# A change to a kernel

A Trainium2 kernel in raw Bass. Each change is traced through the code before it is run; then its result is given, and at the end why.

## The inputs

From the reference program:

~~~python
D_MODEL = 1024
BATCH = 1
SEQ = 512
DEPTH = 2
SWA_Q_HEADS = 8
SWA_KV_HEADS = 2
SWA_HEAD_DIM = 64
WINDOW = 128
ROT_DIM = SWA_HEAD_DIM // 4
ROPE_THETA = 500000.0
GDN_HEADS = 4
GDN_HEAD_DIM = 128
CONV_K = 4
GDN_CHUNK = 64
RET_HEADS = 4
RET_QK_DIM = 256
RET_V_DIM = 512
RET_CHUNK = 128
XPOS_THETA = 10000.0
N_GROUPS = 4
EXPERTS_PER_GROUP = 8
N_EXPERTS = N_GROUPS * EXPERTS_PER_GROUP
TOP_K = 2
D_EXPERT = 512
MOE_BLOCK = 128
EPS = 1e-6
SWA_Q_W = SWA_Q_HEADS * SWA_HEAD_DIM
SWA_KV_W = SWA_KV_HEADS * SWA_HEAD_DIM
GDN_W = GDN_HEADS * GDN_HEAD_DIM
EVEN_SPLITS = (SWA_Q_W, SWA_KV_W, SWA_KV_W, 3 * GDN_W, GDN_W, GDN_HEADS, GDN_HEADS)
EVEN_IN = SWA_Q_W + 2 * SWA_KV_W + 4 * GDN_W + 2 * GDN_HEADS
EVEN_MIX = SWA_Q_W + GDN_W
RET_QK_W = RET_HEADS * RET_QK_DIM
RET_V_W = RET_HEADS * RET_V_DIM
ODD_SPLITS = (RET_QK_W, RET_QK_W, RET_V_W, RET_V_W)
ODD_IN = 2 * RET_QK_W + 2 * RET_V_W
ODD_MIX = RET_V_W
kernel_name = 'hybrid_swa_gdn_retention_hmoe'
def setup_inputs(seed: int = 0) -> dict:
    key = jax.random.key(seed)
    ks = jax.random.split(key, 24)
    f32 = jnp.float32
    n_even = (DEPTH + 1) // 2
    n_odd = DEPTH // 2
    def normal(k, shape, scale):
        return jax.random.normal(k, shape, f32) * scale
    def gain(k, shape):
        return 1.0 + 0.02 * jax.random.normal(k, shape, f32)
    dt = jnp.exp(jax.random.uniform(ks[5], (n_even, GDN_HEADS), f32, np.log(1e-3), np.log(1e-1)))
    return {
        'x': normal(ks[0], (BATCH, SEQ, D_MODEL), 1.0),
        'ln_mix_even': gain(ks[1], (n_even, D_MODEL)),
        'w_in_even': normal(ks[2], (n_even, D_MODEL, EVEN_IN), D_MODEL ** -0.5),
        'conv_w_even': normal(ks[3], (n_even, CONV_K, 3 * GDN_W), CONV_K ** -0.5),
        'a_log_even': jnp.log(jax.random.uniform(ks[4], (n_even, GDN_HEADS), f32, 1.0, 16.0)),
        'dt_bias_even': dt + jnp.log(-jnp.expm1(-dt)),
        'q_gain_even': gain(ks[6], (n_even, SWA_HEAD_DIM)),
        'k_gain_even': gain(ks[7], (n_even, SWA_HEAD_DIM)),
        'sinks_even': normal(ks[8], (n_even, SWA_Q_HEADS), 1.0),
        'gdn_gain_even': gain(ks[9], (n_even, GDN_HEAD_DIM)),
        'w_out_even': normal(ks[10], (n_even, EVEN_MIX, D_MODEL), EVEN_MIX ** -0.5),
        'ln_mix_odd': gain(ks[11], (n_odd, D_MODEL)),
        'w_in_odd': normal(ks[12], (n_odd, D_MODEL, ODD_IN), D_MODEL ** -0.5),
        'w_out_odd': normal(ks[13], (n_odd, ODD_MIX, D_MODEL), ODD_MIX ** -0.5),
        'ln_ffn': gain(ks[14], (DEPTH, D_MODEL)),
        'w_router_group': normal(ks[15], (DEPTH, D_MODEL, N_GROUPS), D_MODEL ** -0.5),
        'b_router_group': normal(ks[16], (DEPTH, N_GROUPS), 0.01),
        'w_router_expert': normal(ks[17], (DEPTH, D_MODEL, N_EXPERTS), D_MODEL ** -0.5),
        'b_router_expert': normal(ks[18], (DEPTH, N_EXPERTS), 0.01),
        'w_gate': normal(ks[19], (DEPTH, N_EXPERTS, D_MODEL, D_EXPERT), D_MODEL ** -0.5),
        'w_up': normal(ks[20], (DEPTH, N_EXPERTS, D_MODEL, D_EXPERT), D_MODEL ** -0.5),
        'w_down': normal(ks[21], (DEPTH, N_EXPERTS, D_EXPERT, D_MODEL), D_EXPERT ** -0.5),
    }
def setup_inputs(seed=0):
    import zlib
    import numpy as np
    out = dict(_drawn_inputs(seed))
    spreads = {}
    factors = {'k_gain_even': 2.751}
    for name, (base, spread) in spreads.items():
        noise = np.random.default_rng([zlib.crc32(name.encode()), seed]).standard_normal(out[name].shape)
        drawn = base * np.exp(spread * noise) if base else spread * noise
        out[name] = jnp.asarray(drawn.astype(out[name].dtype))
    for name, factor in factors.items():
        out[name] = (out[name] * factor).astype(out[name].dtype)
    return out
~~~

## The kernel

This version passes the check below. Parts that the changes do not touch are left out, as marked.

~~~python
from contextlib import ExitStack
import numpy as np
import concourse.bass as bass
from concourse import mybir
F32 = mybir.dt.float32
F32R = mybir.dt.float32r
I32 = mybir.dt.int32
ALU = mybir.AluOpType
ACT = mybir.ActivationFunctionType
AX = mybir.AxisListType.X
P = 128
D = 1024
SEQ = 512
NT = SEQ // P
KT = D // P
EPS = 1e-6
BIG = 1e30
RING = 6
SLOT = 4096
AH, AKV, ADH = 8, 2, 64
AQK = AH + AKV
GH, GD, CONV, CH = 4, 128, 4, 128
LEVELS = 7
HB = CH // 2
RH, RQ, RV = 4, 256, 512
NG, EPG, NE, DE = 4, 8, 32, 512
# ... lines 27 to 47 left out
    half = ADH // 8
# ... lines 49 to 64 left out
def columns(tables):
    at, n = {}, 0
    for name, a in tables.items():
        at[name] = (n, n + a.shape[1])
        n += a.shape[1]
    return at, n
def program(nc, x, ln_mix_even, w_in_even, conv_w_even, a_log_even, dt_bias_even, q_gain_even, k_gain_even,
            sinks_even, gdn_gain_even, w_out_even, ln_mix_odd, w_in_odd, w_out_odd, ln_ffn,
            w_router_group, b_router_group, w_router_expert, b_router_expert, w_gate, w_up, w_down,
            const_even, const_odd, out, upto=4):
# ... lines 75 to 81 stand in the diff
            return ctx.enter_context(nc.sbuf_tensor(name, shape, dt))
        def sem(name):
            return ctx.enter_context(nc.semaphore(name))
        def sb_twin(name, shape):
            at = -(-nc.sbuf_base // 32) * 32
            t = sb(name, shape)
            return t, nc.alloc_sbuf_tensor_at(name + "_r", shape, F32R, offset=at)
        ring, ring_r = sb_twin("ring", [P, RING, SLOT])
        X = sb("X", [P, NT, D])
# ... lines 91 to 97 stand in the diff
        WR = sb("WR", [P, KT, NR])
        br = sb("br", [P, NR])
        gcol = sb("gcol", [P, 2, KT])
# ... lines 101 to 104 left out
        PB = [ctx.enter_context(nc.psum_tensor(f"bank{i}", [P, 512], F32)) for i in range(8)]
# ... lines 106 to 108 left out
        ident, ones = const("ident"), const("ones")
        HTU = ring_r[:, 1, :].rearrange("p (k n) -> p k n", k=KT)
        HTU0 = ring_r[:, 4, :].rearrange("p (k n) -> p k n", k=KT)
        WU0 = ring_r[:, 5, :]
        WU = [ring_r[:, 5, :], ring_r[:, 0, :]]
# ... lines 114 to 126 left out
        def slot_of(c):
            return ring[:, c % RING, :]
# ... lines 129 to 134 left out
        c_q = len(chunks)
# ... lines 136 to 148 left out
        c_moe = [len(chunks)]
# ... lines 150 to 160 left out
        odd_order = [("qk", 0)]
        for h in range(RH):
            odd_order += [("v", h), ("z", h)] + ([("qk", h + 1)] if h < RH - 1 else []) + [("out", h)]
        odd_at = {}
        RAW = RING // 2
# ... lines 166 to 170 left out
        c_moe.append(len(chunks))
        for i in range(NE // 2):
            chunks += [[None]] * 6
# ... lines 174 to 181 stand in the diff
        ss_done, rstd_done, xn_done, tr_done, tr_out_a, tr_out_d = (sem(s) for s in (
            "ss_done", "rstd_done", "xn_done", "tr_done", "tr_out_a", "tr_out_d"))
        act_step, dve_step, pool_step = sem("act_step"), sem("dve_step"), sem("pool_step")
        S = {}
        def sg(name):
            if name not in S:
                S[name] = sem(name)
            return S[name]
        class Steps:
            def __init__(self, eng, s):
                self.eng, self.sem, self.n = eng, s, 0
            def __call__(self, ins):
                ins.then_inc(self.sem, 1)
                self.n += 1
            def wait(self):
                self.eng.wait_ge(self.sem, self.n)
            def then(self, ins):
                self(ins)
                self.wait()
# ... lines 201 to 210 stand in the diff
            for t in range(NT):
                square_act(act, ph, t)
# ... lines 213 to 226 stand in the diff
                    pool.wait_ge(*(moe_wait(0, "routed", 1) if ph == 2 else (xn_done, NT * (ph // 2 + 1))))
# ... lines 228 to 266 stand in the diff
        qk_gain, sink_b, alog_b, dtb_b, gdn_gain = prm[:, 0:640], prm[:, 640:648], prm[:, 648:652], prm[:, 652:656], prm[:, 656:784]
        smalls = s_(400)
# ... lines 269 to 287 left out
        G_STAGES = dict(g_by_dve=("g_pre", "g_one", "g_gates", "g_left"), g_by_act=("g_exp", "g_ln"))
        def g_stage(name):
# ... lines 290 to 296 stand in the diff
            return c_q, WUQ, slice((i - 2) * SLOT // 4, (i - 1) * SLOT // 4)
        def split_kvq_act(act, i):
# ... lines 299 to 309 stand in the diff
            if n >= 4 * GH:
                return
            h, i = n // 4, n % 4
            c = gdn_at[h]
            act.wait_ge(w_landed[c % RING], landed(c))
# ... lines 315 to 318 left out
            act.copy(gdn_part(WU0, n), gdn_part(slot_of(c), n)).then_inc(sg("e_upper"), 1)
        def split_gdn_pool(pool, n):
            c = gdn_at[n // 4]
            pool.wait_ge(sg("e_upper"), E_GDN + n + 1)
            pool.tensor_tensor(gdn_part(ring_r[:, c % RING, :], n), gdn_part(slot_of(c), n), gdn_part(WU0, n).bitcast(F32), ALU.subtract).then_inc(sg("e_lower"), 1)
        def oute_part(i):
            return c_oute + i // 4, slice(i % 4 * SLOT // 4, (i % 4 + 1) * SLOT // 4)
        def split_oute_act(act, i):
            c, a = oute_part(i)
            act.wait_ge(sg("d_z"), GH)
            act.wait_ge(w_landed[c % RING], landed(c))
            act.copy(ring_r[:, 4 + i // 4, a], slot_of(c)[:, a]).then_inc(sg("e_upper"), 1)
# ... lines 331 to 347 stand in the diff
            pe.wait_ge(sg("a_proj_out"), 8)
            for n in range(5):
# ... lines 350 to 352 left out
            for t in range(NT):
# ... lines 354 to 358 left out
                pe.transpose(PB[6][:, t * P:(t + 1) * P], QKv[:, t, 512:640], ident).then_inc(sg("a_qt"), 1)
# ... lines 360 to 395 left out
        def attn_act(act, step):
# ... lines 397 to 425 left out
            for t in range(NT):
# ... lines 427 to 433 left out
                for hp in range(4):
                    act.wait_ge(sg("a_pt"), 4 * t + hp + 1)
                    o = PT[:, 2 * hp:2 * hp + 2, w]
                    act.copy(o, PB[4 + hp % 2][:, :].rearrange("p (h n) -> p h n", h=2)[:, :, w]).then_inc(sg("a_pt_out"), 1)
# ... lines 438 to 441 left out
        def attn_pool(pool, step):
            pool.wait_ge(sg("a_sums"), 1)
            step.then(pool.tensor_scalar(a_rs, a_ss, 1.0 / ADH, EPS, ALU.mult, ALU.add))
# ... lines 445 to 450 stand in the diff
            step.then(dve.tensor_tensor(gv(g_raw), A1[:, :, 768:772], bh(dtb_b), ALU.add))
            step.then(dve.tensor_scalar(g_val, g_raw, -1.0, None, ALU.mult))
# ... lines 453 to 455 left out
            dve.tensor_scalar(g_e, g_e, 1.0, None, ALU.add).then_inc(sg("g_by_dve"), 1)
# ... lines 457 to 467 left out
            dve.tensor_reduce(a_ss.rearrange("p (t h) -> p t h", t=NT), sq_tmp.rearrange("p t (h d) -> p t h d", d=ADH), AX, ALU.add).then_inc(sg("a_sums"), 1)
# ... lines 469 to 498 left out
            for t in range(NT):
# ... lines 500 to 518 left out
                dve.tensor_tensor(XN[:, t, 0:512].rearrange("p (h d) -> p h d", h=AH), PB[6][:, :].rearrange("p (h d) -> p h d", h=AH),
                                  a_rec[:, :, None].to_broadcast([P, AH, ADH]), ALU.mult).then_inc(sg("a_y"), 1)
# ... lines 521 to 527 left out
        def g_left_bank(eng, n):
            eng.wait_ge(*((sg("d_zs"), n // 4 + 1) if n % 4 == 3 else (sg("d_x"), 3 * (n // 4) + n % 4 + 1)))
        def gproj_pe(pe, n):
            if n >= 4 * GH:
# ... lines 532 to 538 stand in the diff
                mm = split_mm(pe, g_bank(n)[:, :], [a[:, k, :] for a in w], (HTU0[:, k, :], HT_r[:, k, :]), k == 0, k == KT - 1)
            mm.then_inc(sg("d_z" if s == 3 else "d_proj"), 1)
        def gproj_act(act, n):
# ... lines 542 to 544 left out
            if s < 3:
# ... lines 546 to 550 left out
                act.copy(xc[:, s, 3:515], g_bank(n)[:, :]).then_inc(sg("d_x"), 1)
# ... lines 552 to 607 left out
        def sq(bank, r, t, n=0):
            return bank[r, (n * NT + t) * HB:(n * NT + t + 1) * HB]
        def gdn_pe(pe):
# ... lines 611 to 639 left out
            def kk(h):
# ... lines 641 to 734 left out
        def gdn_act(act, step):
# ... lines 736 to 749 left out
            def scaled(h):
# ... lines 751 to 754 left out
                for t in range(NT):
# ... lines 756 to 760 left out
                    last = act.activation(H.vb[:, t, :], vT[:, t * P:(t + 1) * P], ACT.Copy, scale=vb_scale[:, b])
# ... lines 762 to 783 left out
            def out_squares(h):
                H = heads[h]
                act.wait_ge(sg("d_o_out"), nth(h, NT - 1, NT))
                for t in range(NT):
                    last = act.activation(H.e_dec[:, t, :], H.og[:, t, :], ACT.Square, accum_out=H.o_ss[:, t:t + 1])
# ... lines 789 to 838 left out
        def gdn_dve(dve, step):
# ... lines 840 to 864 left out
                dve.tensor_tensor(ring_r[:, c % RING, a], slot_of(c)[:, a], ring_r[:, 4 + i // 4, a].bitcast(F32), ALU.subtract).then_inc(sg("e_lower"), 1)
# ... lines 866 to 871 left out
            def products(h):
# ... lines 873 to 875 left out
                def within(b):
                    kk = (H.A, H.B)[b][:, :].rearrange("p (t s n) -> p t s n", t=2, s=2)
                    for r in HALVES:
                        step(dve.tensor_tensor(H.Ec[r, 2 * b:2 * b + 2, :], kk[r, :, 1, r], H.e_dec[r, 2 * b:2 * b + 2, r], ALU.mult))
                def across(b):
                    kk = (H.A, H.B)[b][:, :].rearrange("p (t s n) -> p t s n", t=2, s=2)
# ... lines 882 to 987 left out
        def oute_pe(pe):
            pe.wait_ge(sg("d_y"), GH)
# ... lines 990 to 996 left out
            for n in range(8):
# ... lines 998 to 1001 left out
                router_pe(pe, 0, n)
                for g in range(2):
# ... lines 1004 to 1010 stand in the diff
            router_pe(pe, 0, 8)
        def oute_act(act):
            for n in range(8):
                t, g = n // 2, n % 2
                act.wait_ge(sg("m_tr"), n + 1)
                act.copy(YTU[:, 4 * g:4 * g + 4, t * P:(t + 1) * P], PB[n % 4][:, :].rearrange("p (k q) -> p k q", k=4)).then_inc(sg("m_tr_a"), 1)
        def oute_dve(dve):
            for n in range(8):
                t, g = n // 2, n % 2
                at = (slice(None), slice(4 * g, 4 * g + 4), slice(t * P, (t + 1) * P))
                dve.wait_ge(sg("m_tr_a"), n + 1)
                dve.tensor_tensor(YTL[at], PB[n % 4][:, :].rearrange("p (k q) -> p k q", k=4), YTU[at].bitcast(F32), ALU.subtract).then_inc(sg("m_tr_d"), 1)
            router_gain(dve, 0)
            for n in range(8):
# ... lines 1025 to 1027 left out
                dve.tensor_tensor(xs, xs, PB[4 + n % 2][:, :], ALU.add).then_inc(resid, 1)
# ... lines 1029 to 1031 left out
        PAIRS = NE // 2
# ... lines 1033 to 1069 left out
        def moe_wait(l, name, value):
            if by := route_of(name):
                return sg(by), l * len(ROUTE[by]) + ROUTE[by].index(name) + value
            return moe_sem(l, name), value + l * PER_LAYER.get(name, 0)
# ... lines 1074 to 1152 left out
            dve.tensor_tensor(WR[:, :, :], WR[:, :, :], gcol[:, l, :, None].to_broadcast([P, KT, NR]), ALU.mult).then_inc(moe_sem(l, "gain"), 1)
# ... lines 1154 to 1185 left out
        def route_dve(dve, l, step):
# ... lines 1187 to 1213 left out
            dve.tensor_tensor(MM, M1, M2, ALU.add).then_inc(ms("masks"), 1)
# ... lines 1215 to 1219 left out
        def gates_dve(dve, l, step):
            ms = lambda n: moe_sem(l, n)
            mw = lambda n, v: moe_wait(l, n, v)
# ... lines 1223 to 1230 left out
            step(dve.tensor_tensor(GG, M1, M2, ALU.add))
            step.then(dve.tensor_reduce(cnt_f, PB[5][:, NT * NE:(NT + 1) * NE], AX, ALU.max))
# ... lines 1233 to 1238 stand in the diff
        def one(e):
            return slice(e, e + 1) if isinstance(e, int) else bass.ds(e, 1)
# ... lines 1241 to 1277 left out
        def comb_mm(pe, bank, m, b):
            t, half = m // 2, m % 2
            for i, part in enumerate((YU, YL)):
                mm = pe.matmul(bank[:, :], OT[b][:, t * P:(t + 1) * P], part[:, half * 512:(half + 1) * 512], start=(i == 0), stop=(i == 1))
            return mm
        def y_upper(act, half):
            return act.copy(YU[:, half * 512:(half + 1) * 512], BY[half][:, :])
        def y_lower(dve, half):
            o = (slice(None), slice(half * 512, (half + 1) * 512))
            return dve.tensor_tensor(YL[o], BY[half][:, :], YU[o].bitcast(F32), ALU.subtract)
        def hidden_mul(dve, b):
# ... lines 1289 to 1295 stand in the diff
        def w_two(l, q, k):
            return [slot_of(c_moe[l] + q + u).rearrange("p (k n) -> p k n", k=k) for u in range(2)]
        def pairs_loop(eng, pair):
# ... lines 1299 to 1305 left out
        def is_at(i, n):
            return isinstance(i, int) and i == n
        def experts_pe(pe, l):
            ms = lambda n: moe_sem(l, n)
            mw = lambda n, v: moe_wait(l, n, v)
            last = PAIRS - 1
# ... lines 1312 to 1316 left out
            def up(i):
                for u in range(2):
                    pe.wait_ge(*w_need(l, 2 + u, i))
                hidden_mm(pe, BU, range(2), w_two(l, 2, KT)).then_inc(ms("up"), 1)
# ... lines 1321 to 1333 left out
            def combine(i, b, ms_):
                for m in ms_:
# ... lines 1336 to 1344 stand in the diff
                    if is_at(i, 0):
                        pe.wait_ge(*mw("xn_lower", NT))
                if not is_at(i, 0):
# ... lines 1348 to 1425 left out
        def experts_act(act, l, step):
            ms = lambda n: moe_sem(l, n)
            mw = lambda n, v: moe_wait(l, n, v)
            last = PAIRS - 1
            def x_gathered(i, half):
                act.wait_ge(*mw("gat", 2 * i + half + 1))
                act.copy(XG[:, half * 512:(half + 1) * 512], BX[half][:, :]).then_inc(ms("xg"), 1)
            def slot_gates(i, b):
                act.wait_ge(*mw("ot", i + 1))
                if not (is_at(i, 0) or is_at(i, 1)):
                    act.wait_ge(*mw("comb", 8 * i - 8))
# ... lines 1437 to 1442 stand in the diff
                    y_upper(act, half).then_inc(ms("y_upper"), 1)
            def pair(i, b):
                more = not is_at(i, last)
# ... lines 1446 to 1450 left out
                act.copy(HHT, BH[:, :]).then_inc(ms("ht_out"), 1)
# ... lines 1452 to 1476 left out
        def experts_dve(dve, l, step):
            ms = lambda n: moe_sem(l, n)
            mw = lambda n, v: moe_wait(l, n, v)
            last = PAIRS - 1
            pair_slots = const("slot")[:, None, None, :].to_broadcast([P, NT, 2, SLOTS])
            by_pair = lambda a: a.rearrange("p t (u s) -> p t u s", u=2)
            def of_pair(a, i):
                cols = a[:, :, slice(2 * i, 2 * i + 2) if isinstance(i, int) else bass.ds(2 * i, 2)]
# ... lines 1485 to 1492 left out
            def hidden(i, b):
                dve.wait_ge(*mw("sil", i + 1))
                dve.wait_ge(*mw("gs_out", i + 1))
                dve.wait_ge(*mw("up", i + 1))
# ... lines 1497 to 1509 stand in the diff
                        add(i, m)
            def pair(i, b):
                more = not is_at(i, last)
# ... lines 1513 to 1539 left out
            with dve.If(n_most < SLOTS + 1):
                for m in range(8):
                    add(last, m)
# ... lines 1543 to 1550 stand in the diff
                dve.wait_ge(*mw("added", 8 * PAIRS))
                with dve.Fori(1, SEQ // SLOTS) as b:
                    dve.tensor_scalar(POSM, POSM, -float(SLOTS), None, ALU.add).then_inc(ms("v_pos"), 1)
                    dve.wait_ge(ms("v_pos"), b)
                    alone(dve)
                    with dve.Fori(0, PAIRS) as i:
# ... lines 1557 to 1571 left out
                        for m in range(8):
                            ins = dve.tensor_tensor(x_part(m), x_part(m), PB[m][:, :], ALU.add)
                        ins.then_inc(over_done(l, "v_added"), 1)
# ... lines 1575 to 1585 stand in the diff
                c = c_moe[l] + q
                sp.wait_ge(*(released[c - RING] if is_at(i, 0) else freed(l, q, i)))
                src = mats[q // 2].rearrange("e (p k) n -> p e (k n)", p=P)[:, one(2 * i + q % 2), :]
                sp.dma_start(slot_of(c), src.rearrange("p e n -> p (e n)"), max_dma_last_dim=4096).then_inc(w_landed[c % RING], 16)
# ... lines 1590 to 1594 left out
        def overflow_sp(sp, l):
            ms = lambda n: moe_sem(l, n)
            mw = lambda n, v: moe_wait(l, n, v)
            sp.wait_ge(*mw("routed", 1))
            n_most = sp.value_load(cnt[0:1, 0:1], min_val=0, max_val=SEQ)
            with sp.If(n_most > SLOTS):
                sp.wait_ge(*mw("y", NE))
                with sp.Fori(1, SEQ // SLOTS) as b:
                    with sp.Fori(0, PAIRS) as i:
                        n = (b - 1) * PAIRS + i
                        for q, name in enumerate(("v_g0", "v_g1", "v_u0", "v_u1", "v_y0", "v_y1")):
                            src = (w_gate[l], w_up[l], w_down[l])[q // 2].rearrange("e (p k) n -> p e (k n)", p=P)[:, bass.ds(2 * i + q % 2, 1), :]
                            sp.dma_start(w_over(l), src.rearrange("p e n -> p (e n)"), max_dma_last_dim=4096).then_inc(ms("v_w"), 16)
                            sp.wait_ge(*over_wait(l, name, n))
# ... lines 1609 to 1623 left out
        VO = XN[:, 0:2, :].rearrange("p a (b n) -> p (a b) n", b=2)
        ZS = XN[:, 2:4, :].rearrange("p a (b n) -> p (a b) n", b=2)
# ... lines 1626 to 1647 stand in the diff
        left = [(sg(a), b) for a, b in left]
        def ret_qk_pe(pe, h):
            j, c, w = odd_chunk("qk", h)
            w = [a.rearrange("p (k s n) -> p k s n", k=KT, s=2) for a in w]
            for s in range(2):
                for par in range(2):
                    if h:
                        pe.wait_ge(sg("r_o_out"), NT * (h - 1) + 2 * s + par + 1)
# ... lines 1656 to 1661 stand in the diff
            ret_qk_pe(pe, 0)
            for h in range(RH):
                j, c, w = odd_chunk("v", h)
                w = [a.rearrange("p (k n) -> p k n", k=KT) for a in w]
                for t in range(NT):
# ... lines 1667 to 1670 left out
                    for k in range(KT):
                        if t == 0:
                            pe.wait_ge(sg("r_lower"), 4 * j + k // 2 + 1)
# ... lines 1674 to 1747 left out
        def ret_act(act, step):
            act.wait_ge(odd_in, 16)
            at = lambda name, h: odd_at[name, h][0]
# ... lines 1751 to 1756 left out
            for h in range(RH):
                split_act(act, at("z", h))
                for t in range(NT):
                    act.wait_ge(sg("r_v"), NT * h + t + 1)
                    act.copy(VO[:, t, :], PB[4 + t % 2][:, :]).then_inc(sg("r_v_out"), 1)
                z_out(h, 0)
                split_act(act, at("qk", h + 1) if h < RH - 1 else at("out", h))
                for t in range(NT):
                    act.wait_ge(sg("r_o"), NT * h + t + 1)
                    step.then(act.activation(OY[:, t, :], PB[t][:, :], ACT.Square, accum_out=r_ss[:, t:t + 1]))
                    act.copy(OY[:, t, :], PB[t][:, :]).then_inc(sg("r_o_out"), 1)
# ... lines 1768 to 1775 left out
                if h < RH - 1:
                    split_act(act, at("v", h + 1))
# ... lines 1778 to 1791 stand in the diff
            def rotate(h, which):
                for s, R in which:
# ... lines 1794 to 1801 left out
                    dve.tensor_tensor(R[:, 1, :], rtmp[2], rtmp[3], ALU.add).then_inc(sg("r_rot"), 1)
                    step.wait()
                    dve.wait_ge(sg("r_rot"), 2 * h + s + 1)
            def yt_lower(h, t):
                dve.wait_ge(sg("r_yt"), NT * h + t + 1)
                dve.tensor_tensor(YTl[:, t], PB[6 + t % 2][:, :].rearrange("p (j q) -> p j q", j=4), YTr[:, t].bitcast(F32), ALU.subtract).then_inc(sg("r_ytl"), 1)
# ... lines 1808 to 1853 left out
        stored = sem("stored")
        R_END = (0, R_EVEN, R_MOE0, R_ODD, R_MOE1)[upto]
        block = ctx.enter_context(nc.Block())
# ... lines 1857 to 1865 stand in the diff
                    sp.wait_ge(sg("d_qd"), GH)
                elif c == gdn_at[1]:
                    sp.wait_ge(sg("a_proj"), 8)
                elif c >= RING:
                    sp.wait_ge(*released[c - RING])
                for dst, src in chunks[c]:
                    sp.dma_start(dst(slot_of(c)), src).then_inc(w_landed[c % RING], 16)
# ... lines 1873 to 1883 stand in the diff
                overflow_sp(sp, 1)
            for t in range(NT):
                sp.wait_ge(resid, R_END - NT + t + 1 if upto == 4 else R_END)
                sp.dma_start(out[0].rearrange("(t p) d -> p t d", p=P)[:, t, :], X[:, t, :]).then_inc(stored, 16)
            sp.wait_ge(stored, 16 * NT)
        @block.gpsimd
# ... lines 1890 to 1899 stand in the diff
                             (alog_b, a_log_even[0:1, :].to_broadcast([P, GH])),
                             (dtb_b, dt_bias_even[0:1, :].to_broadcast([P, GH])),
                             (gdn_gain, gdn_gain_even[0:1, :].to_broadcast([P, GD]))):
                pool.dma_start(dst, src).then_inc(params_in, 16)
            pool.dma_start(cwr[0:48, :], conv_w_even[0].rearrange("i (c n) -> (i c) n", n=P)).then_inc(params_in, 16)
            if upto > 1:
                route_pool(pool, 0)
            if upto > 1:
                pool.dma_start(gcol[:, :, :], ln_ffn.rearrange("l (p k) -> p l k", p=P)).then_inc(gcol_in, 16)
# ... lines 1909 to 1911 left out
            for n in range(4, 4 * GH):
                split_gdn_pool(pool, n)
# ... lines 1914 to 1929 stand in the diff
        @block.scalar
# ... lines 1931 to 1937 stand in the diff
            gdn_act(act, step)
            oute_act(act)
            for l in range(2):
                if upto > 2 * l + 1:
                    router_act(act, l)
# ... lines 1943 to 1959 stand in the diff
            for l in range(2):
                if upto > 2 * l + 1:
# ... lines 1962 to 1968 stand in the diff
            norm_pe(pe, 0)
            attn_pe(pe)
# ... lines 1971 to 1998 left out
~~~

## The check

Each version is built for the chip and then run in the instruction-level simulator with its race detector on. The run must end, and the outputs must be finite and agree with the reference within bounds. A version can fail by a data race, a semaphore race, a deadlock, NaN or inf, wrong values, a read of memory that it has not written, or a refusal by the build. The simulator fills memory that was never written with NaN and refuses most reads of bytes that still belong to an earlier tile.

## Change 1, to the kernel above

~~~diff
--- before.py
+++ after.py
@@ -75,7 +75,7 @@
     tab_even, tab_odd = constants()
     ce, n_even = columns(tab_even)
     co, n_odd = columns(tab_odd)
-    gains = {0: ln_mix_even[0:1, :], 2: ln_mix_odd[0:1, :]}
+    gains = (ln_mix_even, ln_mix_odd)
     ctx = ExitStack()
     with ctx:
         def sb(name, shape, dt=F32):
@@ -91,7 +91,7 @@
         XN, XN_r = sb_twin("XN", [P, NT, D])
         HT, HT_r = sb_twin("HT", [P, KT, SEQ])
         CE = sb("CE", [P, n_even])
-        gainB = sb("gainB", [P, D])
+        gmix = sb("gmix", [P, 2, KT])
         sumsq = sb("sumsq", [P, NT])
         rstd = sb("rstd", [P, NT])
         mhalf = sb("mhalf", [P, 64])
@@ -174,8 +174,8 @@
         def landed(c):
             return 16 * sum(len(chunks[d]) for d in range(c % RING, c + 1, RING))
         w_landed = [sem(f"w_landed{s}") for s in range(RING)]
-        x_in, consts_in, params_in, odd_in, gain_in, router_in, gcol_in = (sem(s) for s in (
-            "x_in", "consts_in", "params_in", "odd_in", "gain_in", "router_in", "gcol_in"))
+        ident_in, consts_in, params_in, odd_in, gain_in, router_in, gcol_in = (sem(s) for s in (
+            "ident_in", "consts_in", "params_in", "odd_in", "gain_in", "router_in", "gcol_in"))
         mhalf_set = sem("mhalf_set")
         turns = sem("turns")
         resid = sem("resid")
@@ -201,10 +201,11 @@
         def alone(eng):
             eng.sem_inc(turns, 1)
         R_EVEN, R_MOE0, R_ODD, R_MOE1 = 8, 12, 12 + 32, 12 + 32 + 4
-        TR_OUT = (0, 8, 12, 20, 24)
+        TR_OUT = (0, 16, 20, 36, 40)
+        NORM_BANKS = {0: ((0, 1, 2, 3), (0, 1, 2, 3)), 2: ((6, 7, 0, 1), (2, 3, 4, 5))}
         def x_wait(eng, ph, t):
             if ph == 0:
-                eng.wait_ge(x_in if t < 2 else sg("x_in_late"), 16)
+                eng.wait_ge(sg(f"x_in{t}"), 16)
             else:
                 eng.wait_ge(resid, [0, 2 * (t + 1), R_EVEN + t + 1, R_ODD - 8 + 2 * (t + 1)][ph])
         def norm_act(act, ph):
@@ -213,14 +214,19 @@
         def square_act(act, ph, t):
             x_wait(act, ph, t)
             act.activation(XN[:, t, :], X[:, t, :], ACT.Square, accum_out=sumsq[:, t:t + 1]).then_inc(ss_done, 1)
-        def norm_act_out(act, ph, after=lambda n: None):
-            if ph:
-                act.wait_ge(*moe_wait(0, "y", NE))
-            for n in range(8):
-                t, kk = n // 2, n % 2
-                act.wait_ge(tr_done, 8 * ph + n + 1)
-                act.copy((HTU if ph else HTU0)[:, 4 * kk:4 * kk + 4, t * P:(t + 1) * P], PB[n % 4][:, :].rearrange("p (k q) -> p k q", k=4)).then_inc(tr_out_a, 1)
-                after(n)
+        def norm_at(ph, q, k):
+            cols = (slice(None), k, slice(2 * q * P, 2 * (q + 1) * P))
+            bank = PB[NORM_BANKS[ph][q][k // 2]][:, (k % 2) * 2 * P:(k % 2 + 1) * 2 * P]
+            return cols, bank, gmix[:, ph // 2, k:k + 1]
+        def norm_act_out(act, ph, q):
+            if q == 0:
+                act.wait_ge(gain_in, 32)
+                if ph:
+                    act.wait_ge(*moe_wait(0, "y", NE))
+            for k in range(KT):
+                at, bank, gain = norm_at(ph, q, k)
+                act.wait_ge(tr_done, 8 * ph + 4 * q + k // 2 + 1)
+                act.activation((HTU if ph else HTU0)[at], bank, ACT.Copy, scale=gain).then_inc(tr_out_a, 1)
         def norm_pool(pool, ph, step, tiles=range(NT)):
             for t in tiles:
                 if ph and t == 0:
@@ -228,39 +234,32 @@
                 pool.wait_ge(ss_done, NT * ph + t + 1)
                 step.then(pool.tensor_scalar(rstd[:, t:t + 1], sumsq[:, t:t + 1], 1.0 / D, EPS, ALU.mult, ALU.add))
                 pool.tensor_tensor(rstd[:, t:t + 1], rstd[:, t:t + 1], mhalf[:, 0:1], ALU.pow).then_inc(rstd_done, 1)
-        def gain_pool(pool, ph):
-            if ph:
-                pool.wait_ge(xn_done, NT)
-            pool.dma_start(gainB[:, :], gains[ph].to_broadcast([P, D])).then_inc(gain_in, 16)
+        def gain_pool(pool):
+            for i in range(2):
+                pool.dma_start(gmix[:, i, :], gains[i][0].rearrange("(p k) -> p k", p=P)).then_inc(gain_in, 16)
+        def rstd_diag(t):
+            return XN[:, t, 0:P]
         def norm_dve(dve, ph, t):
-            if t < 0 or ph >= upto:
-                return
+            if ph == 0 and t == 0:
+                dve.wait_ge(ident_in, 16)
+                dve.wait_ge(gain_in, 32)
             dve.wait_ge(rstd_done, NT * ph + t + 1)
-            dve.wait_ge(gain_in, 16 * (ph // 2 + 1))
-            x_wait(dve, ph, t)
-            dve.scalar_tensor_tensor(XN[:, t, :].rearrange("p (a c) -> p c a", a=2), X[:, t, :].rearrange("p (c a) -> p c a", a=2),
-                                     rstd[:, t:t + 1], gainB[:, :].rearrange("p (c a) -> p c a", a=2),
-                                     ALU.mult, ALU.mult).then_inc(xn_done, 1)
-        def norm_dve_out(dve, ph):
-            for n in range(8):
-                t, kk = n // 2, n % 2
-                dve.wait_ge(tr_out_a, TR_OUT[ph] + n + 1)
-                at = (slice(None), slice(4 * kk, 4 * kk + 4), slice(t * P, (t + 1) * P))
-                dve.tensor_tensor(HT_r[at], PB[n % 4][:, :].rearrange("p (k q) -> p k q", k=4), (HTU if ph else HTU0)[at].bitcast(F32), ALU.subtract).then_inc(tr_out_d, 1)
+            dve.tensor_scalar(rstd_diag(t), ident, rstd[:, t:t + 1], None, ALU.mult).then_inc(xn_done, 1)
+        def norm_dve_out(dve, ph, q, ks):
+            for k in ks:
+                at, bank, gain = norm_at(ph, q, k)
+                dve.wait_ge(tr_out_a, TR_OUT[ph] + KT * q + k - k % 2 + 2)
+                dve.scalar_tensor_tensor(HT_r[at], bank, gain, (HTU if ph else HTU0)[at].bitcast(F32), ALU.mult, ALU.subtract).then_inc(tr_out_d, 1)
         def norm_pe(pe, ph):
-            if ph == 0:
-                pe.wait_ge(consts_in, 16)
-            for n in range(8):
-                t, kk = n // 2, n % 2
+            for t in range(NT):
+                q, half = t // 2, t % 2
                 pe.wait_ge(xn_done, NT * (ph // 2) + t + 1)
-                if n >= 4:
-                    pe.wait_ge(tr_out_d, TR_OUT[ph] + n - 3)
-                for j in range(4):
-                    k = 4 * kk + j
-                    mm = pe.transpose(PB[n % 4][:, j * P:(j + 1) * P], XN[:, t, (k % 2) * 512 + k // 2:(k % 2 + 1) * 512:4], ident)
-                mm.then_inc(tr_done, 1)
-            pe.wait_ge(tr_out_a, TR_OUT[ph + 1])
-            pe.wait_ge(tr_out_d, TR_OUT[ph + 1])
+                for k in range(KT):
+                    if ph == 0 and t == 2 and k % 2 == 0:
+                        pe.wait_ge(tr_out_d, k + 2)
+                    mm = pe.matmul(norm_at(ph, q, k)[1][:, half * P:(half + 1) * P], X[:, t, k:D:KT], rstd_diag(t), start=True, stop=True)
+                    if half and k % 2:
+                        mm.then_inc(tr_done, 1)
         s_ = Carve(SCR, SCR_N)
         prm = s_(640 + 8 + 4 + 4 + 128)
         cwr, cw = s_(128), s_(48)
@@ -290,7 +289,7 @@
             by = next(k for k, v in G_STAGES.items() if name in v)
             return sg(by), G_STAGES[by].index(name) + 1
         WUQ = ring_r[:, 3, :]
-        E_GDN, E_OUT = 6, 6 + 4 * GH
+        E_GDN, E_OUT, E_KVQ = 6, 6 + 4 * GH, 6
         def kvq_part(i):
             if i < 2:
                 return c_kv, WU0, slice(i * KT * 132, (i + 1) * KT * 132)
@@ -299,11 +298,10 @@
             c, up, a = kvq_part(i)
             act.wait_ge(w_landed[c], landed(c))
             act.copy(up[:, a], slot_of(c)[:, a]).then_inc(sg("e_upper"), 1)
-        def split_kvq_pool(pool):
-            for i in range(6):
-                c, up, a = kvq_part(i)
-                pool.wait_ge(sg("e_upper"), i + 1)
-                pool.tensor_tensor(ring_r[:, c, a], slot_of(c)[:, a], up[:, a].bitcast(F32), ALU.subtract).then_inc(sg("e_lower"), 1)
+        def split_kvq_dve(dve, i):
+            c, up, a = kvq_part(i)
+            dve.wait_ge(sg("e_upper"), i + 1)
+            dve.tensor_tensor(ring_r[:, c, a], slot_of(c)[:, a], up[:, a].bitcast(F32), ALU.subtract).then_inc(sg("kvq_lower"), 1)
         def gdn_part(a, n):
             return a.rearrange("p (k s n) -> p k s n", k=KT, s=4)[:, :, n % 4, :]
         def split_gdn_act(act, n):
@@ -331,17 +329,21 @@
         def attn_pe(pe):
             for n in range(8):
                 c, t = (c_kv, n) if n < 4 else (c_q, n - 4)
+                if n in (0, 2):
+                    pe.wait_ge(tr_out_d, KT * (n // 2 + 1))
                 if n >= 4:
                     pe.wait_ge(sg("a_proj_out"), n - 3)
                 width = 264 if n < 4 else 512
                 w = [a[:, 0:KT * width].rearrange("p (k n) -> p k n", k=KT) for a in (WU0 if n < 4 else WUQ, ring_r[:, c, :])]
                 for k in range(KT):
                     if n % 4 == 0 and k % 2 == 0:
-                        pe.wait_ge(sg("e_lower"), 1 + k // 4 if n == 0 else 3 + k // 2)
+                        pe.wait_ge(sg("kvq_lower"), 1 + k // 4 if n == 0 else 3 + k // 2)
                     mm = split_mm(pe, PB[4 + n % 4][:, 0:width], [a[:, k, t * P:(t + 1) * P] for a in (HTU0, HT_r)], [a[:, k, :] for a in w], k == 0, k == KT - 1)
                 mm.then_inc(sg("a_proj"), 1)
             pe.wait_ge(*g_stage("g_gates"))
             pe.wait_ge(params_in, PARAMS)
+            pe.wait_ge(consts_in, 16)
+            pe.wait_ge(ident_in, 16)
             pe.transpose(PB[2][:, 0:48], cwr[0:48, :], ident[0:48, 0:48]).then_inc(sg("d_cw"), 1)
             pe.matmul(PB[0][:, 0:16], const("cum"), g_val, start=True, stop=True)
             pe.matmul(PB[1][:, 0:16], const("chunk"), g_val, start=True, stop=True).then_inc(sg("g_cum"), 1)
@@ -445,6 +447,7 @@
             pool.tensor_tensor(a_rs, a_rs, mhalf[:, 0:40], ALU.pow).then_inc(sg("a_rstd"), 1)
         def attn_dve(dve, step):
             dve.wait_ge(params_in, PARAMS)
+            dve.wait_ge(consts_in, 16)
             dve.wait_ge(sg("a_proj_out"), 4)
             gv = lambda a: a.rearrange("p (t h) -> p t h", t=NT)
             bh = lambda a: a[:, None, :].to_broadcast([P, NT, 4])
@@ -532,7 +535,7 @@
                 return
             h, s = n // 4, n % 4
             w = [a.rearrange("p (k s n) -> p k s n", k=KT, s=4)[:, :, s, :] for a in (WU0, ring_r[:, gdn_at[h] % RING, :])]
-            pe.wait_ge(sg("e_lower"), E_GDN + n + 1)
+            pe.wait_ge(sg("e_lower"), E_GDN - E_KVQ + n + 1)
             if n >= 3:
                 g_left_bank(pe, max(m for m in range(n) if g_bank(m) is g_bank(n)))
             for k in range(KT):
@@ -1004,7 +1007,7 @@
                     w = [ring_r[:, i, :].rearrange("p (k n) -> p k n", k=4) for i in (4 + g, (c_oute + g) % RING)]
                     for j in range(4):
                         if n == 0:
-                            pe.wait_ge(sg("e_lower"), E_OUT + 4 * g + j + 1)
+                            pe.wait_ge(sg("e_lower"), E_OUT - E_KVQ + 4 * g + j + 1)
                         mm = split_mm(pe, PB[4 + n % 2][:, :], [a[:, 4 * g + j, t * P:(t + 1) * P] for a in (YTU, YTL)],
                                       [a[:, j, half * 512:(half + 1) * 512] for a in w], g + j == 0, g == 1 and j == 3)
                 mm.then_inc(sg("m_out"), 1)
@@ -1233,6 +1236,8 @@
             dve.tensor_copy(cnt[:, :], cnt_f).then_inc(ms("routed"), 1)
             dve.wait_ge(*mw("routed", 1))
         BX, BH, BOT, BY, BC = PB[0:2], PB[2], PB[3], PB[4:6], PB[6:8]
+        def comb_bank(i, m):
+            return PB[(6 + m) % 8] if is_at(i, PAIRS - 1) else BC[m % 2]
         BG, BU = BX
         def freed(l, q, n):
             return moe_wait(l, ("gate", "up", "y")[q // 2], n if q < 4 else 2 * n)
@@ -1289,7 +1294,7 @@
             return dve.scalar_tensor_tensor(SIL, SIL, GSL[:, b:b + 1], BU[:, :], ALU.mult, ALU.mult)
         def x_part(m):
             return X[:, m // 2, (m % 2) * 512:(m % 2) * 512 + 512]
-        w_over = lambda l: slot_of(c_moe[l])
+        w_over = lambda l: slot_of(c_moe[l] + 4)
         def w_need(l, q, i):
             c = c_moe[l] + q
             return w_landed[c % RING], landed(c) + 16 * i
@@ -1336,9 +1341,9 @@
                     if m == 0:
                         pe.wait_ge(*mw("y_lower", 2 * i + 2))
                         pe.wait_ge(*mw("ot_out", i + 1))
-                    if not (is_at(i, 0) and m < 2):
+                    if m < 2 if is_at(i, last) else not (is_at(i, 0) and m < 2):
                         pe.wait_ge(*mw("added", 8 * i + m - 1))
-                    comb_mm(pe, BC[m % 2], m, b).then_inc(ms("comb"), 1)
+                    comb_mm(pe, comb_bank(i, m), m, b).then_inc(ms("comb"), 1)
             def gather(i, half):
                 if half == 0:
                     pe.wait_ge(*mw("oh", i + 1))
@@ -1437,6 +1442,8 @@
                 ot_gates(act, b).then_inc(ms("gs_out"), 1)
             def y_out(i):
                 for half in range(2):
+                    if l == 0 and is_at(i, last) and upto > 2:
+                        split_act(act, 0, (2 * half, 2 * half + 1))
                     act.wait_ge(*mw("y", 2 * i + half + 1))
                     if not is_at(i, 0):
                         act.wait_ge(*mw("comb", 8 * i))
@@ -1497,13 +1504,15 @@
                 hidden_mul(dve, b).then_inc(ms("hh"), 1)
             def y_out(i):
                 for half in range(2):
+                    if l == 0 and is_at(i, last) and upto > 2:
+                        split_lower(dve, 0, (2 * half, 2 * half + 1))
                     dve.wait_ge(*mw("y_upper", 2 * i + half + 1))
                     y_lower(dve, half).then_inc(ms("y_lower"), 1)
             def add(i, m):
                 dve.wait_ge(*mw("comb", 8 * i + m + 1))
                 if not is_at(i, 0):
                     dve.wait_ge(*mw("added", 8 * i + m - 7))
-                dve.tensor_tensor(x_part(m), x_part(m), BC[m % 2][:, :], ALU.add).then_inc(ms("added"), 1)
+                dve.tensor_tensor(x_part(m), x_part(m), comb_bank(i, m)[:, :], ALU.add).then_inc(ms("added"), 1)
             def adds(i, ms_):
                 if not is_at(i, -1):
                     for m in ms_:
@@ -1543,8 +1552,8 @@
                     if m % 2:
                         dve.wait_ge(*mw("added", 8 * last + m + 1))
                         dve.sem_inc(resid, 1)
-                    if m % 2 and l == 0:
-                        norm_dve(dve, 2, m // 2 - 1)
+                    if m in (5, 7) and l == 0 and upto > 2:
+                        norm_dve(dve, 2, m // 2 - 2)
             with dve.If(n_most > SLOTS):
                 for m in range(8):
                     add(last, m)
@@ -1575,11 +1584,9 @@
                         dve.wait_ge(*over_wait(l, "v_added", n))
                         alone(dve)
                 dve.sem_inc(resid, NT)
-                if l == 0:
-                    for t in range(NT - 1):
+                if l == 0 and upto > 2:
+                    for t in range(2):
                         norm_dve(dve, 2, t)
-            if l == 0:
-                norm_dve(dve, 2, NT - 1)
         def experts_sp(sp, l):
             mats = (w_gate[l], w_up[l], w_down[l])
             def load(i, q):
@@ -1626,22 +1633,22 @@
         def odd_chunk(name, h):
             j, c = odd_at[name, h]
             return j, c, (WU[j % 2], ring_r[:, c % RING, :])
-        def split_act(act, j):
+        def split_act(act, j, qs=range(4)):
             c = odd_at[odd_order[j]][1]
             act.wait_ge(w_landed[c % RING], landed(c))
             if j < 2:
                 act.wait_ge(*moe_wait(0, ("up", "y")[j], (PAIRS, NE)[j]))
             else:
                 act.wait_ge(*left[j - 2])
-            for q in range(4):
+            for q in qs:
                 at = slice(q * SLOT // 4, (q + 1) * SLOT // 4)
                 act.copy(WU[j % 2][:, at], slot_of(c)[:, at]).then_inc(sg("r_upper"), 1)
-        def split_pool(pool, j):
+        def split_lower(eng, j, qs=range(4)):
             c = odd_at[odd_order[j]][1]
-            for q in range(4):
+            for q in qs:
                 at = slice(q * SLOT // 4, (q + 1) * SLOT // 4)
-                pool.wait_ge(sg("r_upper"), 4 * j + q + 1)
-                pool.tensor_tensor(ring_r[:, c % RING, at], slot_of(c)[:, at], WU[j % 2][:, at].bitcast(F32), ALU.subtract).then_inc(sg("r_lower"), 1)
+                eng.wait_ge(sg("r_upper"), 4 * j + q + 1)
+                eng.tensor_tensor(ring_r[:, c % RING, at], slot_of(c)[:, at], WU[j % 2][:, at].bitcast(F32), ALU.subtract).then_inc(sg("r_lower"), 1)
         left = []
         for name, h in odd_order:
             left.append({"qk": ("r_qk", 2 * h + 2), "v": ("r_v", NT * (h + 1)), "z": ("r_z", NT * (h + 1)), "out": ("r_out", 8 * (h + 1))}[name])
@@ -1656,6 +1663,8 @@
                     for k in range(KT):
                         if s + par == 0:
                             pe.wait_ge(sg("r_lower"), 4 * j + k // 2 + 1)
+                            if h == 0:
+                                pe.wait_ge(tr_out_d, TR_OUT[2] + KT + k + 1)
                         mm = split_mm(pe, PB[2 * s + par][:, :], [a[:, k, s, par:RQ:2] for a in w], (HTU[:, k, :], HT_r[:, k, :]), k == 0, k == KT - 1)
                 mm.then_inc(sg("r_qk"), 1)
         def ret_pe(pe):
@@ -1778,14 +1787,14 @@
         def ret_pool(pool, step):
             at = lambda name, h: odd_at[name, h][0]
             for h in range(RH):
-                split_pool(pool, at("z", h))
-                split_pool(pool, at("qk", h + 1) if h < RH - 1 else at("out", h))
+                split_lower(pool, at("z", h))
+                split_lower(pool, at("qk", h + 1) if h < RH - 1 else at("out", h))
                 pool.wait_ge(sg("r_o_out"), NT * (h + 1))
                 step.then(pool.tensor_scalar(r_rs, r_ss, 1.0 / RV, EPS, ALU.mult, ALU.add))
                 pool.tensor_tensor(r_rs, r_rs, mhalf[:, 0:NT], ALU.pow).then_inc(sg("r_rstd"), 1)
                 if h < RH - 1:
-                    split_pool(pool, at("out", h))
-                    split_pool(pool, at("v", h + 1))
+                    split_lower(pool, at("out", h))
+                    split_lower(pool, at("v", h + 1))
         def ret_dve(dve, step):
             dve.wait_ge(odd_in, 16)
             cs, sn = const_odd_("xcos"), const_odd_("xsin")
@@ -1857,9 +1866,10 @@
         @block.sync
         def _(sp):
             tokens = x[0].rearrange("(t p) d -> p t d", p=P)
-            sp.dma_start(X[:, 0:2, :], tokens[:, 0:2, :]).then_inc(x_in, 16)
-            sp.dma_start(X[:, 2:4, :], tokens[:, 2:4, :]).then_inc(sg("x_in_late"), 16)
-            sp.dma_start(CE[:, :], const_even).then_inc(consts_in, 16)
+            sp.dma_start(X[:, 0, :], tokens[:, 0, :]).then_inc(sg("x_in0"), 16)
+            sp.dma_start(ident, const_even[:, 0:P]).then_inc(ident_in, 16)
+            for t in range(1, NT):
+                sp.dma_start(X[:, t, :], tokens[:, t, :]).then_inc(sg(f"x_in{t}"), 16)
             def load(c):
                 if c in (c_oute, c_oute + 1):
                     sp.wait_ge(sg("d_kk"), GH)
@@ -1873,11 +1883,16 @@
             for c in range(c_moe[0]):
                 if chunks[c]:
                     load(c)
+                if c == c_q:
+                    sp.dma_start(CE[:, P:], const_even[:, P:]).then_inc(consts_in, 16)
+            odd_chunks = [odd_at[name][1] for name in odd_order]
             if upto > 1:
                 experts_sp(sp, 0)
+                for c in odd_chunks[0:RAW] if upto > 2 else ():
+                    load(c)
                 overflow_sp(sp, 0)
             if upto > 2:
-                for c in (odd_at[name][1] for name in odd_order):
+                for c in odd_chunks[RAW:]:
                     load(c)
             if upto > 3:
                 experts_sp(sp, 1)
@@ -1890,10 +1905,9 @@
         def _(pool):
             step = Steps(pool, pool_step)
             pool.memset(mhalf[:, :], -0.5).then_inc(mhalf_set, 1)
-            gain_pool(pool, 0)
+            gain_pool(pool)
             pool.wait_ge(mhalf_set, 1)
             norm_pool(pool, 0, step)
-            split_kvq_pool(pool)
             for dst, src in ((qk_gain[:, 0:512].rearrange("p (h d) -> p h d", h=AH), q_gain_even[0:1, None, :].to_broadcast([P, AH, ADH])),
                              (qk_gain[:, 512:640].rearrange("p (h d) -> p h d", h=AKV), k_gain_even[0:1, None, :].to_broadcast([P, AKV, ADH])),
                              (sink_b, sinks_even[0:1, :].to_broadcast([P, AH])),
@@ -1914,16 +1928,13 @@
             gdn_pool(pool, step)
             if upto > 1:
                 norm_pool(pool, 1, step)
-                if upto > 2:
-                    gain_pool(pool, 2)
                 pool.wait_ge(*moe_wait(0, "logits3", 1))
                 pool.dma_start(SCR[:, CO_AT:SCR_N], const_odd).then_inc(odd_in, 16)
             if upto > 2:
                 if upto > 3:
                     route_pool(pool, 1)
                 norm_pool(pool, 2, step)
-                split_pool(pool, 0)
-                split_pool(pool, 1)
+                split_lower(pool, 1)
                 ret_pool(pool, step)
             if upto > 3:
                 norm_pool(pool, 3, step)
@@ -1931,7 +1942,10 @@
         def _(act):
             step = Steps(act, act_step)
             norm_act(act, 0)
-            norm_act_out(act, 0, lambda n: split_kvq_act(act, (n - 3) // 2) if n in (3, 5) else None)
+            norm_act_out(act, 0, 0)
+            for i in range(2):
+                split_kvq_act(act, i)
+            norm_act_out(act, 0, 1)
             for i in range(2, 6):
                 split_kvq_act(act, i)
             attn_act(act, step)
@@ -1943,17 +1957,24 @@
                     route_act(act, l)
                     experts_act(act, l, step)
                 if l == 0 and upto > 2:
-                    split_act(act, 0)
                     norm_act(act, 2)
-                    norm_act_out(act, 2)
+                    for q in range(2):
+                        norm_act_out(act, 2, q)
                     split_act(act, 1)
                     ret_act(act, step)
         @block.vector
         def _(dve):
             step = Steps(dve, dve_step)
-            for t in range(NT):
+            for t in range(3):
                 norm_dve(dve, 0, t)
-            norm_dve_out(dve, 0)
+            norm_dve_out(dve, 0, 0, range(2))
+            norm_dve(dve, 0, 3)
+            norm_dve_out(dve, 0, 0, range(2, KT))
+            for i in range(2):
+                split_kvq_dve(dve, i)
+            norm_dve_out(dve, 0, 1, range(KT))
+            for i in range(2, 6):
+                split_kvq_dve(dve, i)
             attn_dve(dve, step)
             gdn_dve(dve, step)
             oute_dve(dve)
@@ -1962,7 +1983,11 @@
                     route_dve(dve, l, step)
                     experts_dve(dve, l, step)
                 if l == 0 and upto > 2:
-                    norm_dve_out(dve, 2)
+                    norm_dve(dve, 2, 2)
+                    norm_dve_out(dve, 2, 0, range(2))
+                    norm_dve(dve, 2, 3)
+                    norm_dve_out(dve, 2, 0, range(2, KT))
+                    norm_dve_out(dve, 2, 1, range(KT))
                     ret_dve(dve, step)
         @block.tensor
         def _(pe):
~~~

### Trace

1. The hunks, in order.
 - Gains become a tuple. `gainB` (4096 B) becomes `gmix` (64 B). Semaphores `x_in0..3`, `ident_in` and `kvq_lower` appear.
 - `TR_OUT` and `NORM_BANKS` change. The norm becomes a matmul of X with diag(rstd), with gain applied at eviction.
 - The kvq lower split moves from Pool to DVE; `e_lower` waits drop by `E_KVQ`.
 - Attention gets waits on `tr_out_d`, `consts_in` and `ident_in`.
 - The last pair's combine spreads over eight banks; the overflow weight slot moves from `c_moe` to `c_moe + 4`.
 - Odd chunk 0 is split inside `y_out(last)` on ACT and DVE; three odd loads move ahead of `overflow_sp`.
 - The `CE` load is cut in two; the engine programs are reordered.

2. Arithmetic of the new norm. The stationary operand is `X[:, t, k:D:KT]`, 128 columns, so output partition p holds feature 8p+k. `gmix` is loaded by "(p k) -> p k", so `gmix[p,i,k]` is gain[8p+k]. The old column walk `(k % 2) * 512 + k // 2` step 4 over the (a, c) layout also gives feature 8p+k. The moving operand is `ident` times rstd per token row, so token columns are scaled correctly. Both operands are F32, as in the `const("cum")` matmul. The values agree.

3. Bank packing. `norm_at` gives k even columns 0:256 and k odd 256:512 of a bank, with half picking 128 inside. Four matmuls with start=True share a bank. The Trainium skill's PSUM page says start clears bits and not data, and nothing accumulates here, so earlier quarters stay.

4. Counts. `tr_done` rises only for odd t and odd k: 4 per q, 8 per phase, which matches `8 * ph + 4 * q + k // 2 + 1` (phase 2: 17 to 24). `tr_out_a` and `tr_out_d` rise 16 per phase, with 4 for the router, so 0,16,20,36,40 is right.

5. Does ACT collide with DVE or PE on a bank? DVE waits `KT * q + k - k % 2 + 2`: k=0 and 1 need 2, k=6 and 7 need 8, so ACT has finished both halves of that bank. In phase 0, t=2, PE waits `tr_out_d` at k+2: 2,4,6,8, before each of banks 0..3. All q=0 readers are gone. Closed.

6. Deadlock in phase 0? DVE makes diag 0,1,2, then k=0,1 of q0, then diag 3, then the rest. ACT has done all four squares first. PE t=2 needs `xn_done` 3 and `tr_out_d` 2, both already ahead. ACT then splits kv parts 0,1 and q1; DVE takes the same order. PE attention n=0 needs `tr_out_d` 8 and `kvq_lower` 1 and 2; n=2 needs 16; n=4 needs `kvq_lower` 3..6. Everything progresses.

7. Removed waits: does PE read X before it lands? X[t] lands before ACT's square, then `ss_done`, `rstd_done` and `xn_done` reach PE. `XN[:, t, 0:P]` is written by the square first, and DVE's rewrite follows `rstd_done`. Pool's next rstd write waits on `xn_done` 4. DVE waits `ident_in` and both gain DMAs (32); ACT waits 32 also.

8. Constants. PE waits `consts_in` before the "cum" matmul, and DVE at the start of `attn_dve`. The split load puts `const_even[:, 0:P]` into `ident`, which needs ident to be the first table column; the table order is in lines left out. `CE[:, P:]` is loaded after the c_q chunk with no dependency on those readers, so no cycle.

9. `e_lower`: kvq contributed 6 and now contributes none. gdn n waits n+1; out waits 16+4g+j+1. `e_upper` still carries the 6 from ACT, so `E_GDN` there is right. The separate `kvq_lower` keeps DVE's increments out of Pool's count.

10. Last combine. `comb_bank` gives m=0..7 banks 6,7,0,1,2,3,4,5. m=0 waits `added` 8*15-1=119 and m=1 waits 120, which frees BC from pair 14. Banks 0 and 1 held gate and up: `hh` followed `sil` and `up` reads before y. Bank 2 was drained by `ht_out` before y. Bank 3 is covered by `ot_out`, banks 4 and 5 by `y_lower` 32. DVE reads the same function in `add(last, m)`.

11. Phase 2 banks. q0 uses 6,7,0,1 and q1 uses 2,3,4,5. The diag for t=0 comes at m=5, after `added` for m=0..5; diag 1 at m=7; diags 2 and 3 later. So q0's banks (m=0..3) and q1's (m=4..7) are read first, and X tiles are complete before PE reads them. In overflow, diags 0 and 1 come after the loop; `xn_done` still totals 4.

12. `ret_qk_pe(0)` writes bank 0 first. At k=0 it waits 20+8+1=29, so all of q0 (banks 6,7,0,1) is drained; at k=7 it waits 36, before banks 1, 2, 3. The removed tail waits of `norm_pe` are replaced.

13. Early split of odd chunk 0. The conditions y-NE for slots 0 and 1 and up-PAIRS for slot 5 fit c_moe at slot 2: gates 2,3, ups 4,5, downs 0,1. The raw odd chunks then fit slots 2,3,4, freed by gate and up. SP issues these after the last expert loads, so ACT's `w_landed` wait before y of pair 15 can be met. ACT copies q 0,1, y_upper, q 2,3, y_upper; DVE mirrors it.

14. Does overflow trample them? `w_over` is now slot 0, a down slot, and SP waits y NE first. WU[1] is slot 0 too, but ACT writes it after phase 2, behind resid and thus behind `v_added`. PE's overflow work against unread banks 0..5 hangs on one-hots which DVE builds after `added` 128; the PE lines are left out.

15. Semaphore race on `r_lower`, now raised by DVE (j=0) and Pool (j=1)? Pool needs `r_upper` 5, which ACT raises after phase 2 eviction, after `tr_done`, after `xn_done` raised by DVE behind its four `r_lower` increments. The Trainium skill gives the Vector queue as strict FIFO. Ordered.

16. Weighing. No printed line yields a failure. The riskiest access is the eight-bank combine followed by norm matmuls, closed by diag 0 following `added` for m=5 and by diags 2 and 3 following m=7; next is `r_lower` with two writers, closed in step 15. What remains is the place of ident in the table and the left-out overflow lines. The forecast is a pass.

Verdict before the run: it passes the check (chance of passing: 82 in 100).

### Result

The version passed the check. It also gave the right result on a Trainium2 chip.

## Why change 1 passed

A near version failed with a data race:

~~~text
PsumBankConflict: PSUM bank conflict (core 0): DVE READ(bank0) and the earlier Activation READ(bank0) both use PSUM bank 0, partitions 0-31, and nothing orders them: the earlier instruction is Activation instruction #6 and engine DVE is only synchronized with Activation instructions through #5.
Prior Instruction I-684 : ACT Activation wait:S[tr_done]>=1 out=[dt.float32r@ring_r_49_set+16896:[[24576, 128], [1, 256]]] in=[dt.float32@bank0_set+256:[[512, 128], [1, 256]], 0, dt.float32@gmix_set+1:[[16, 128], [1, 1]], 0] func=ActivationFunctionType.Copy  update:S[tr_out_a]++1
[cut]
~~~

From that version to this one:

~~~diff
--- before.py
+++ after.py
@@ -249,5 +249,5 @@
             for k in ks:
                 at, bank, gain = norm_at(ph, q, k)
-                dve.wait_ge(tr_out_a, TR_OUT[ph] + KT * q + k + 1)
+                dve.wait_ge(tr_out_a, TR_OUT[ph] + KT * q + k - k % 2 + 2)
                 dve.scalar_tensor_tensor(HT_r[at], bank, gain, (HTU if ph else HTU0)[at].bitcast(F32), ALU.mult, ALU.subtract).then_inc(tr_out_d, 1)
         def norm_pe(pe, ph):
~~~

The easiest place to break is the eviction of a norm bank. `norm_at` packs two k values into one bank, and `norm_act_out` and `norm_dve_out` both read that bank, ACT first. If DVE starts on k even once ACT has finished only that k, ACT may still be reading k+1 in the same bank.

The near version waited for `TR_OUT[ph] + KT * q + k + 1`. For phase 0, q=0, k=0 that is 1. The message names I-684, Activation instruction #6, reading `bank0_set+256` with gain `gmix_set+1`: this is k=1, after four squares and k=0. DVE was synchronized only through #5, so its read of bank 0 was unordered against it.

This version waits for `k - k % 2 + 2`, which is 2 for k=0 and 1, and 8 for k=6 and 7, so ACT has left the whole bank.

The rule is in the message, and the Trainium skill's PSUM page agrees: two engines on one bank and quadrant collide, two reads included. PE is kept off by `tr_done`, and by `pe.wait_ge(tr_out_d, k + 2)` before it refills banks 0 to 3. In phase 2 the two q halves use different banks, and `ret_qk_pe` waits `tr_out_d` 29 to 36.

The trace in hindsight. Step 5 decided it: it computed the waits "k=0 and 1 need 2, k=6 and 7 need 8" and drew the right conclusion, that ACT has finished both halves of the bank. That is exactly what the near version lacked. Step 16 ranked the eight-bank combine as the riskiest access instead. Step 8 left open whether `ident` is the first table column, step 13 took the ring slots partly from left-out chunk lines, and step 14 left the PE overflow lines open. The pass and the correct chip result support the first two; whether either run entered the overflow branch is not shown.

To carry over. When a change packs two pieces into one PSUM bank and two engines evict them in turn, check that the second engine waits until the first has finished the whole bank, even though both only read.
